# A change to a kernel

A Trainium2 kernel in raw Bass. Each change is traced through the code before it is run; then its result is given, and at the end why.

## The inputs

From the reference program:

~~~python
D_MODEL = 1024
BATCH = 1
SEQ = 1024
DEPTH = 1
HEAD_DIM = 64
SWA_HEADS = 8
SWA_KV_HEADS = 2
SWA_WINDOW = 128
DSA_HEADS = 8
DSA_KV_RANK = 128
IDX_HEADS = 8
IDX_DIM = 64
IDX_TOPK_MAX = 256
DSA_QBLOCK = 128
REL_BUCKETS = 32
REL_MAX_DIST = 128
N_SELF_HEADS = SWA_HEADS + DSA_HEADS
MEM_LEN = 256
MEM_HEADS = 4
MEM_HEAD_DIM = D_MODEL // MEM_HEADS
D_FF = 4 * D_MODEL
DN_ALPHA = (2.0 * DEPTH) ** 0.25
DN_BETA = (8.0 * DEPTH) ** -0.25
LN_EPS = 1e-5
NEG_INF = -1e30
IN_SPLITS = (SWA_HEADS * HEAD_DIM,
             SWA_KV_HEADS * HEAD_DIM,
             SWA_KV_HEADS * HEAD_DIM,
             DSA_HEADS * HEAD_DIM,
             DSA_KV_RANK,
             IDX_HEADS * IDX_DIM,
             IDX_DIM,
             IDX_HEADS)
D_IN = sum(IN_SPLITS)
MIX_WIDTH = (SWA_HEADS + DSA_HEADS) * HEAD_DIM
GRID_W = 64
CTX_LEN = 256
N_MIXERS = 2
M_HEADS = 4
M_DV = D_MODEL // M_HEADS
M_DK = M_DV // 2
M_CHUNK = 128
F_GROUPS = 8
F_GROUP_DIM = D_MODEL // F_GROUPS
def setup_inputs(seed=0):
    out = dict(first_inputs(seed))
    for name, value in second_inputs(seed + 1).items():
        if name != "x":
            out[name + "_2"] = value
    return out
def setup_inputs(seed=0):
    import zlib
    import numpy as np
    out = dict(_drawn_inputs(seed))
    spreads = {}
    factors = {'b_in': 4.199,
     'swa_sinks': 22.079,
     'dsa_kv_norm_g': 6.282,
     'idx_k_ln_g': 5.163,
     'idx_k_ln_b': 8.0,
     'b_o': 2.748,
     'xa_bq': 52.223,
     'xa_bkv': 4.273,
     'xa_bo': 2.711,
     'b_up': 3.939,
     'b_down': 2.961,
     'ffn_conv_b_2': 7.803}
    for name, (base, spread) in spreads.items():
        noise = np.random.default_rng([zlib.crc32(name.encode()), seed]).standard_normal(out[name].shape)
        drawn = base * np.exp(spread * noise) if base else spread * noise
        out[name] = __import__('jax').numpy.asarray(drawn.astype(out[name].dtype))
    for name, factor in factors.items():
        out[name] = (out[name] * factor).astype(out[name].dtype)
    return out
~~~

## The kernel

This version passes the check below. Parts that the changes do not touch are left out, as marked.

~~~python
from contextlib import ExitStack
import numpy as np
import concourse.bass as bass
from concourse import mybir
F32 = mybir.dt.float32
F32R = mybir.dt.float32r
BF16 = mybir.dt.bfloat16
ALU = mybir.AluOpType
ACT = mybir.ActivationFunctionType
AX = mybir.AxisListType
P = 128
D = 1024
T = 1024
NT = T // P
KC = D // P
# ... lines 16 to 44 left out
def bases(*stages):
    at, out = 0, {}
    for name, n in stages:
        out[name] = at
        at += n
    out["end"] = at
# ... lines 51 to 55 left out
TT = bases(("misc", 8), ("wo", 32), ("xv", 4), ("xo", 32), ("down", 128), ("ck", 2), ("cv", 4),
           ("mk", 8), ("mv", 16), ("mout", 32), ("down2", 96))
# ... lines 58 to 100 left out
def build_program(nc, I, out):
    with ExitStack() as ctx:
        def sb(name, shape, dt=F32):
            return ctx.enter_context(nc.sbuf_tensor(name, shape, dt))
        def sb_twice(name, shape):
            at = (nc.sbuf_base + 31) // 32 * 32
            t = sb(name, shape)
            assert nc.sbuf_base == at + 4 * int(np.prod(shape[1:]))
            return t, nc.alloc_sbuf_tensor_at(name + "_parts", shape, F32R, offset=at)
# ... lines 110 to 134 left out
        def view(base, at, shape):
            n = int(np.prod(shape))
            v = base[:, at:at + n]
# ... lines 138 to 204 left out
        WLO = [view(w, 0, (4 * BW,)) for w in WBr_f]
        WHI = [view(w, 4 * BW, (4 * BW,)) for w in WBr_f]
        X_HI = XT_r
# ... lines 208 to 211 left out
        X_LO3 = view(R_r, 0, (KC, T))
        X_LO0 = [view(R_r, at + k * T, (T,)) for at, ks in ((0, 4), (8192, 4)) for k in range(ks)]
        Q_HI, Q_LO = X_HI, X_LO1
        HALF = BW // 2
# ... lines 216 to 244 left out
        krow = view(Qf, 7 * T + BW, (BW,))
        MM = ROW[:, 0, :]
        SEL = view(ROWf, T, (2 * MH, P))
        KS = view(ROWf, 2 * T, (2, BW))
        DD = view(WB0f, 0, (2, BW))
        PP = DD
        WI = view(WB0f, 2048, (2, BW))
        QS = view(WB0f, 3072, (2, BW))
        qT = view(XRf, 0, (MH, T))
        kT = view(XRf, 4 * T, (MH, T))
        OB = [view(R, 15580, (DV,)), OB1[:, :]]
        WO_H = [WB1f[:, 2048 * i:2048 * i + 2048].rearrange("p (k n) -> p k n", k=KC) for i in range(2)]
        O_TILES = [4, 3, 5, 2, 6, 1, 7, 0]
        o_slots = [view(EX, DV * i, (DV,)) for i in range(16)] + [view(WB0f, 1024 + DV * i, (DV,)) for i in range(4)]
        def o_slot(h, m):
            if h < 2:
                return o_slots[2 * m + h]
            if h == 2:
                return o_slots[16 + m] if m < 4 else o_slots[m - 4]
            return o_slots[4 + m]
        def o_ready(h, m):
            return 4 * h + m // 2
        def o_used(h, m):
            return max(10 + m, o_ready(h, m) + 2)
# ... lines 269 to 274 stand in the diff
        TC = view(R, 12288, (2, T))
        cw = view(R, 14336, (4, 4))
        XS = view(R, 12288, (4, BW))
        S = {}
        def s(name):
            if name not in S:
                S[name] = sem(name)
            return S[name]
        f_ready, f_free, t_ready, t_free = s("f_ready"), s("f_free"), s("t_ready"), s("t_free")
        w_in = [s("w_in0"), s("w_in1")]
        u_ready, u_free = s("u_ready"), s("u_free")
        rows_in, cols_in, own_dve, own_act = s("rows_in"), s("cols_in"), s("own_dve"), s("own_act")
        def cols_of(w, a, b):
            return w[:, a:b].rearrange("(k p) n -> p k n", p=P)
        w_in_w = I["w_in"][0]
        fine = []
        blocks = []
        def block_of(pieces, done_sem, done_at):
            blocks.append((pieces, done_sem, done_at))
        for name, a in (("qa", 0), ("qb", 768), ("iq", 1408)):
            block_of([(0, BW, cols_of(w_in_w, a, a + BW))], f_ready, FT[name] + 8)
        block_of([(0, 256, cols_of(w_in_w, 512, 768)), (256, 384, cols_of(w_in_w, 1280, 1408)),
                  (384, 456, cols_of(w_in_w, 1920, 1992))], t_ready, TT["misc"] + 8)
        WO0 = len(blocks)
        def fine_blocks(w, sem_, at, tiles):
            for j in range(4):
                fine.append(len(blocks))
                block_of([cols_of(w, 256 * j, 256 * j + 256)], sem_, at + tiles * (j + 1))
        fine_blocks(I["w_o"][0], t_ready, TT["wo"], 8)
        for name, w, a0, n, ds_, tiles in (("xk", "xa_wkv", 0, 2, f_ready, 4), ("xv", "xa_wkv", D, 2, t_ready, 2)):
            for j in range(n):
                block_of([(0, BW, cols_of(I[w][0], a0 + BW * j, a0 + BW * j + BW))], ds_,
                         (FT if ds_ is f_ready else TT)[name] + tiles * (j + 1))
        XQ0 = len(blocks)
        fine_blocks(I["xa_wq"][0], f_ready, FT["xq"], 4)
        XO0 = len(blocks)
        fine_blocks(I["xa_wo"][0], t_ready, TT["xo"], 8)
        UP0 = len(blocks)
        N_UP = FF // BW
        for g in range(N_UP):
            for j in range(2):
                block_of([None, None], f_ready, FT["up"] + 8 * g + 4 * j + 4)
            for j in range(2):
                block_of([None], t_ready, TT["down"] + 16 * g + (8 * j + 8 if g < N_UP - 1 else 16))
        assert UP0 % 2 == 0
        M0 = len(blocks)
        m_w = I["m_in_w_2"][0]
        for name, a0, n, ds_, tiles in (("ck", 512, 1, t_ready, 2), ("cv", 1024, 2, t_ready, 2), ("mq", 0, 1, f_ready, 8),
                                        ("mk", 512, 1, t_ready, 8), ("mv", 1024, 2, t_ready, 8)):
            for j in range(n):
# ... lines 325 to 331 stand in the diff
        N_G = (N_CH - 6) // 4
        for n in (0, 3, 3, 1, 1) + (3, 3, 3, 3, 1, 1) * N_G + (3, 3, 3, 1, 1):
            block_of([None] * n, f_ready, 0)
        LOOP0, TAIL0 = G0 + 5, G0 + 5 + 6 * N_G
        assert 6 + 4 * N_G == N_CH and LOOP0 % 2 == 0
        def hidden_slot(c):
            return (c + 2) % 4
        F1, F2 = 12, 16 + 4 * N_UP
        LAST_TILES = [(t, j) for j in range(2) for t in range(4)] + [(t, j) for t in range(4, NT) for j in range(2)]
        LAST_ADDS = [range(5)] + [range(t + 4, t + 5) for t in range(1, 4)] + [range(2 * t, 2 * t + 2) for t in range(4, NT)]
        def split_count(b):
            return fine.index(b) + 1 + (4 * N_UP if b >= MO0 else 0)
        def loaded(b):
            return 16 * sum(len(p) for i, (p, _, _) in enumerate(blocks[:b + 1]) if i % 2 == b % 2)
        CTX_STEPS = [(c if d == 0 else 1 - c, d) for c in range(2) for d in range(2)]
        X_STEPS = [(c if d == 0 else NC - 1 - c, d) for c in range(NC) for d in range(2)]
        block = ctx.enter_context(nc.Block())
        @block.sync
        def _(sp):
            for t in range(NT):
                sp.dma_start(XR[:, t, :], I["x"][0, t * P:t * P + P, :]).then_inc(s(f"x_in{t}"), 16)
            def load(b):
                if b >= 2:
                    sp.wait_ge(blocks[b - 2][1], blocks[b - 2][2])
                if b in fine:
                    sp.dma_start(WRAW[b % 2].rearrange("p (k n) -> p k n", k=KC), blocks[b][0][0]).then_inc(w_in[b % 2], 16)
                    return
                for a, z, src in blocks[b][0]:
# ... lines 360 to 373 left out
            for n in range(NT):
                for j in range(ADA_N // ADA_W * n, ADA_N // ADA_W * (n + 1)):
                    if j >= 2:
                        sp.wait_ge(u_ready, UJ[("ada", j - 2)] + 1)
                    sp.dma_start(adaw[:, j % 2], cols_of(I["ada_w_2"][0], ADA_W * j, ADA_W * j + ADA_W)).then_inc(s(f"ada_in{j % 2}"), 16)
# ... lines 379 to 398 left out
            for gi in range(2):
                for d in range(2):
                    a = 3072 + 8 * d + 4 * gi
                    sp.dma_start(GW[:, :, 64 * gi + 32 * d:64 * gi + 32 * d + 4], cols_of(m_w, a, a + 4)).then_inc(s("gw_in"), 16)
# ... lines 403 to 405 left out
            with sp.Fori(0, N_UP) as g:
                for j in range(2):
                    sp.wait_ge(t_ready, g * 16 + (TT["down"] - 8 + 8 * j))
# ... lines 409 to 422 left out
            sp.wait_ge(blocks[M0 + 5][1], blocks[M0 + 5][2])
            for j in range(4):
                if j >= 2:
                    sp.wait_ge(s("o_pre"), 4 * j - 4)
                sp.dma_start(WO_H[j % 2], cols_of(m_w, 2048 + DV * j, 2304 + DV * j)).then_inc(s(f"wo_in{j % 2}"), 16)
# ... lines 428 to 434 left out
            for b in range(MO0, MO0 + 2):
                load(b)
            load_up(0, 0, G0_RAW, s("g0_in"))
            for b in range(MO0 + 2, MO0 + 4):
# ... lines 439 to 446 left out
            sp.wait_ge(t_ready, down0)
# ... lines 448 to 454 left out
            with sp.Fori(0, N_G) as g:
                sp.wait_ge(t_ready, g * 16 + (down0 + 8))
                load_up(g, 3, WRAW[0], w_in[0])
                sp.wait_ge(t_ready, g * 16 + (down0 + 16))
# ... lines 459 to 467 left out
            sp.wait_ge(t_ready, down0 + 16 * N_G + 8)
            load_up(N_G, 3, WRAW[0], w_in[0])
            sp.wait_ge(t_ready, down0 + 16 * N_G + 16)
# ... lines 471 to 483 left out
        def _(pe):
# ... lines 485 to 488 left out
            def bank_t(n):
                if n >= 4:
                    pe.wait_ge(t_free, n - 3)
                return PS[:, 4 + n % 4, :]
# ... lines 493 to 511 left out
            def gemm_t(n0, w, x=XT, tiles=NT, a=0, z=BW, kc=KC):
                for t in range(tiles):
                    o = bank_t(n0 + t)
# ... lines 515 to 517 left out
                    m.then_inc(t_ready, 1)
            def product(o, terms, first=True, last=True):
                for i, ((a_hi, a_lo), (b_hi, b_lo)) in enumerate(terms):
                    pe.matmul(o, lhsT=a_hi, rhs=b_hi, start=(first and i == 0), stop=False)
                    pe.matmul(o, lhsT=a_hi, rhs=b_lo, start=False, stop=False)
                    m = pe.matmul(o, lhsT=a_lo, rhs=b_hi, start=False, stop=(last and i == len(terms) - 1))
                return m
            def pair(v_hi, v_lo, *at):
                return v_hi[at], v_lo[at]
            W_UP = [[w[i].rearrange("p (k n) -> p k n", k=KC) for w in (WHI, WLO)] for i in range(2)]
            W_DOWN = [[w[i].rearrange("p (k n) -> p k n", k=4) for w in (WHI, WLO)] for i in range(2)]
            every = slice(None)
            def split_weights(b):
                pe.wait_ge(s("w_lo"), split_count(b))
                return W_UP[b % 2]
            def product_t(n0, b0, x_hi, x_lo, ready=None):
                for j in range(4):
                    w = split_weights(b0 + j)
                    for t in range(NT):
                        if j == 0 and ready:
                            ready(t)
                        product(bank_t(n0 + 8 * j + t)[:, 0:HALF], [(pair(x_hi, x_lo, every, k, slice(t * P, t * P + P)),
                                                                     pair(*w, every, k, every)) for k in range(KC)]).then_inc(t_ready, 1)
# ... lines 541 to 569 left out
            for h in range(NH):
                hp = slice(DH * (h % 2), DH * (h % 2) + DH)
# ... lines 572 to 584 left out
            def window_logits(m, e):
                o, c0 = shared(("a_log", m, e)), ORDER[m]
                lo, q = max(c0 - 1, 0), slice(c0 * P, c0 * P + P)
                width, r = (c0 + 1 - lo) * P, e % 2
                hp = slice(DH * r, DH * r + DH)
# ... lines 590 to 610 left out
            def index_dots(k, h, c):
                o, hp, b = shared(("ix", k, h, c)), slice(DH * (h % 2), DH * (h % 2) + DH), ORDER[k]
# ... lines 613 to 620 left out
            def latent_query(n, r):
                o, q, hp = shared(("query", n, r)), slice(ORDER[n] * P, ORDER[n] * P + P), slice(DH * r, DH * r + DH)
# ... lines 623 to 625 left out
            def sparse_logits(g):
# ... lines 627 to 632 left out
                L = (ORDER[n] + 1) * P
# ... lines 634 to 684 left out
            product_t(TT["wo"], WO0, Q_HI, Q_LO, lambda t: pe.wait_ge(s("q_lo"), t + 1))
# ... lines 686 to 699 left out
            for j in range(2):
                for j2 in (2 * j, 2 * j + 1):
                    w = split_weights(XQ0 + j2)
                    for f in range(2):
                        for h in range(2):
                            o = bank(FT["xq"] + 4 * j2 + 2 * f + h)
                            product(o, [(pair(*w, every, k, slice(f * P, f * P + P)),
                                         (X_HI[:, k, h * BW:h * BW + BW], X_LO0[k][:, h * BW:h * BW + BW])) for k in range(KC)]
# ... lines 708 to 744 left out
            product_t(TT["xo"], XO0, Q_HI, Q_LO)
            transposes("xt2", XR, s("ln_done"), lambda h: 2 * NT + 4 * h + 4)
            pe.wait_ge(f_free, FT["up"])
            def up1(g):
                for j in range(2):
                    pe.wait_ge(s("w_lo"), g * 4 + (F1 + 1 + j))
                    for f in range(2):
                        for h in range(2):
                            n = FT["up"] + 4 * j + 2 * f + h
                            pe.wait_ge(f_free, g * 8 + (n - 3))
                            product(PS[:, n % 4, :], [(pair(*W_UP[j], every, k, slice(f * P, f * P + P)),
                                                       pair(X_HI, X_LO1, every, k, slice(h * BW, h * BW + BW))) for k in range(KC)]
                                    ).then_inc(f_ready, 1)
            def down1(g, j, t, n):
                pe.wait_ge(t_free, g * 16 + (n - 3))
                product(PS[:, 4 + n % 4, :], [(pair(H_HI, H_LO, every, k, slice(t * P, t * P + P)),
                                               pair(*W_DOWN[j], every, k, every)) for k in range(4)]).then_inc(t_ready, 1)
# ... lines 762 to 769 left out
            G = N_UP - 1
# ... lines 771 to 889 left out
                m.then_inc(f_ready, 1)
                if n % 2 == 0 and n < 6:
                    begin_ctx(n // 2 + 1)
                state_ctx(n // 2, (2 * (n % 2), 2 * (n % 2) + 1))
            pe.wait_ge(s("m_w"), 4)
            pe.wait_ge(s("m_cu"), 16)
            gemm_t(TT["mk"], weights(M0 + 4))
            for h in range(MH):
                for half in range(2):
                    pe.wait_ge(t_free, TT["mk"] + 4 * half + 4)
                    o = bank(FT["kT"] + 2 * h + half)
                    for j in range(4):
                        m = pe.transpose(o[:, j * P:j * P + P], KK[:, 4 * half + j, h * P:h * P + P], ident[:, :])
                    m.then_inc(f_ready, 1)
            for j in range(2):
                gemm_t(TT["mv"] + 8 * j, weights(M0 + 5 + j))
            pe.wait_ge(f_free, FT["yT"])
            gate_columns(NC, 0, 1)
            pe.wait_ge(t_free, TT["mout"])
            pe.wait_ge(s("v_one"), 2)
            scan()
            pe.wait_ge(s("m_h"), 16)
            pe.wait_ge(s("m_cu"), 80)
# ... lines 913 to 919 stand in the diff
                for j in range(4):
                    m = pe.transpose(o[:, j * P:j * P + P], XN[:, 4 * h + j, k * P:k * P + P], ident[:, :])
                m.then_inc(f_ready, 1)
            def up2_tile(o, part, h, buf):
                return product(o, [(pair(*W_UP[buf], every, k, slice(part * P, part * P + P)),
                                    (X_HI[:, k, h * BW:h * BW + BW], X_LO2[h][:, k, :])) for k in range(KC)])
            def up2(g, c, buf, at):
                pe.wait_ge(s("w_lo"), g * 6 + at)
                for m_ in range(4):
                    n = FT["up2"] + 4 * c + m_
                    pe.wait_ge(f_free, g * 16 + (n - 3))
# ... lines 931 to 939 stand in the diff
                turn_rows(i)
            pe.wait_ge(s("w_lo"), F2 + 1)
            pe.wait_ge(s("xf_lo"), 8)
            first_up2(FT["xtf"] + XF_UP, 0, 0)
            for i in range(XF_UP, 16):
                turn_rows(i)
            first_up2(FT["up2"] + 1, 1, 0)
            pe.wait_ge(s("xf_lo"), 16)
            first_up2(FT["up2"] + 2, 0, 1)
            first_up2(FT["up2"] + 3, 1, 1)
            def terms2(t, ks, c0, buf):
                return [(pair(H_HI, H_LO, every, hidden_slot(c0 + k), slice(t * P, t * P + P)),
                         pair(*W_DOWN[buf], every, k, every)) for k in ks]
            def down2(g, c0, n_k, bufs, at, base):
                pe.wait_ge(s("hidden"), g * 4 + (c0 + n_k + 2))
                for j in range(2):
                    pe.wait_ge(s("w_lo"), g * 6 + (at + j))
                    for t in range(NT):
                        n = base + 8 * j + t
                        pe.wait_ge(t_free, g * 16 + (n - 3))
                        product(PS[:, 4 + n % 4, :], terms2(t, range(n_k), c0, bufs[j])).then_inc(t_ready, 1)
            for c in range(1, 3):
                up2(0, c, 1 - c % 2, F2 + c + 1)
# ... lines 963 to 973 left out
            for i in range(4):
                pe.wait_ge(t_free, base + i - 3)
                product(PS[:, 4 + (base + i) % 4, :], terms2(i, range(3), c0, 1), last=False)
            pe.wait_ge(s("hidden"), c0 + 6)
            for i, (t, j) in enumerate(LAST_TILES):
                o = PS[:, 4 + (base + i) % 4, :]
                if i < 4:
                    product(o, terms2(t, [3], c0, 1), first=False).then_inc(t_ready, 1)
# ... lines 982 to 985 left out
                product(o, terms2(t, range(4), c0, 1 - j)).then_inc(t_ready, 1)
        @block.scalar
        def _(act):
# ... lines 989 to 1002 left out
            def split(buf, at, width=4 * BW):
                act.wait_ge(w_in[buf], at)
                act.activation(WHI[buf][:, 0:width], WRAW[buf][:, 0:width], ACT.Copy).then_inc(s("w_hi"), 1)
            def split_block(b):
                split(b % 2, loaded(b))
            def empty_high(name, sem_, scale=lambda k: 1.0):
                for i in range(16):
                    n = FT[name] + i
                    act.wait_ge(f_ready, n + 1)
                    act.activation(X_HI[:, i % KC, BW * (i // KC):BW * (i // KC) + BW], PS[:, n % 4, :], ACT.Copy, scale=scale(i % KC)).then_inc(s(sem_), 1)
# ... lines 1013 to 1015 left out
            def layer_norm(i):
                for t in range(NT + 1):
                    if t < NT:
                        tile_root(i, t)
                    if t >= 1:
                        act.wait_ge(s("ln_half"), NT * i + t)
                        act.activation(XR[:, t - 1, :], XR[:, t - 1, :], ACT.Copy, scale=rs[:, t - 1:t]).then_inc(s("ln_scaled"), 1)
# ... lines 1023 to 1059 left out
            for h in range(2):
# ... lines 1061 to 1063 left out
                for kv in range(2):
                    for r in range(2):
                        mark(act.activation(kaT[DH * r:DH * r + DH, kv, a:z], kaS[DH * kv:DH * kv + DH, h, :], ACT.Copy))
# ... lines 1067 to 1074 left out
            act.wait_ge(t_ready, TT["misc"] + 8)
# ... lines 1076 to 1088 left out
            def empty_shared(job):
# ... lines 1090 to 1092 left out
                if kind == "a_t":
                    m, b = job[1:]
                    if ORDER[m] == 0:
                        ins = act.activation(PS_T[:, b % 2, 1:4:2, :], o.rearrange("p (a b c) -> p a b c", a=2, b=2)[:, :, 1, :], ACT.Copy)
                    else:
                        ins = act.activation(PS_T[:, b % 2, :, :].rearrange("p a b -> p (a b)"), o, ACT.Copy)
                elif kind == "a_out":
                    m, b = ORDER[job[1]], job[2]
                    ins = act.activation(Q[:, b, m * P:m * P + P], o[:, 0:P], ACT.Copy)
                elif kind == "query":
                    n, r = job[1:]
                    ins = act.activation(QL[:, r:NH:2, :], o.rearrange("p (a b) -> p a b", a=4), ACT.Copy, scale=DH ** -0.5)
                elif kind == "d_out":
                    n = ORDER[job[1]]
                    ins = act.activation(Q[:, 4:8, n * P:n * P + P], o.rearrange("p (a b) -> p a b", a=4), ACT.Copy)
# ... lines 1108 to 1114 left out
                else:
# ... lines 1116 to 1118 left out
                    ins = act.activation(modr[0:2, n % 2, ADA_W * part:ADA_W * part + ADA_W], o[0:2, 0:ADA_W], ACT.Copy)
                ins.then_inc(u_free, 1)
            L = (ORDER[1] + 1) * P
# ... lines 1122 to 1127 left out
            for n, i in A_SLOTS:
# ... lines 1129 to 1132 left out
                if 0 <= g - 1 < NH * NT:
                    h, L = (g - 1) % NH, (ORDER[(g - 1) // NH] + 1) * P
                    act.wait_ge(s("d_r"), g)
                    act.activation(LG[:, h % 2, 0:L], LG[:, h % 2, 0:L], ACT.Copy, scale=dend[:, h:h + 1]).then_inc(s("d_n"), 1)
                for place in ("first", "out", "query0"):
                    job(place)
                if 0 <= g < NH * NT:
                    L = (ORDER[n] + 1) * P
# ... lines 1141 to 1145 left out
                if 0 <= g - 1 < NH * NT:
# ... lines 1147 to 1150 left out
                    act.activation(PT[:, 8 * (h % 2):8 * (h % 2) + L // P, :].rearrange("p a b -> p (a b)"),
                                   PSf[:, 2048:2048 + L], ACT.Copy).then_inc(s("d_te"), 1)
                job("ix0")
                if 0 <= g - 2 < NH * NT:
# ... lines 1155 to 1158 left out
                    act.activation(OL[:, h, :], PS[:, 6, 0:P], ACT.Copy).then_inc(s("d_oe"), 1)
# ... lines 1160 to 1165 left out
            for t in range(NT):
                act.activation(Q_HI[:, :, t * P:t * P + P], Q[:, :, t * P:t * P + P], ACT.Copy).then_inc(s("q_hi"), 1)
# ... lines 1168 to 1188 left out
            for i in range(NT + 1):
                if i >= 1:
                    t = i - 1
                    act.wait_ge(s("x_t"), t + 1)
                    act.activation(XPT[:, t % 2, :], PSf[:, 2048 + 1024 * (t % 2):3072 + 1024 * (t % 2)], ACT.Copy).then_inc(s("x_te"), 1)
# ... lines 1194 to 1239 left out
            def gate_inputs(name, halves, width):
                act.wait_ge(s("gw_in"), 128)
                for h in range(halves):
                    n, at = FT[name] + h, slice(h * width, h * width + width)
                    act.wait_ge(f_ready, n + 1)
                    mark(act.activation(lf[0:GR, at], PS[64:GM, n % 4, 0:width], ACT.Copy))
                    empty(n, li[0:GR, at], bias=gb[0:GR, 0:1], width=width, rows=GR)
                    settled()
                    act.activation(lf[0:GR, at], lf[0:GR, at], ACT.Identity, bias=gb[0:GR, 1:2]).then_inc(s("g_in"), 1)
# ... lines 1249 to 1322 left out
                head_roots(k)
            act.wait_ge(s("o_y"), 1)
            load_rows2((ROW[:, 0, :], mods_d[0, 2 * D:3 * D]), (ROW[:, 1, :], I["ada_b_2"][0, 2 * D:3 * D]),
                       (ROW[:, 2, :], I["post_mix_g_2"][0]))
            split_block(MO0)
            empty_high("yT", "y_hi", scale=lambda k: cols[:, COLS["m_norm"][0] + k:COLS["m_norm"][0] + k + 1])
            for b in range(MO0 + 1, MO0 + 4):
                split_block(b)
            def new_rows(t):
                u = NT + t
                act.wait_ge(s("x_new"), t + 1)
                mark(act.activation(XN[:, t, :], XR[:, t, :], ACT.Square, accum_out=ve[:, u:u + 1]))
                settled()
                act.activation(sdv[:, u:u + 1], ve[:, u:u + 1], ACT.Sqrt, bias=eps_col, scale=1.0 / D).then_inc(s("x_sd"), 1)
            def scale_rows(t):
                act.wait_ge(s("x_rs"), t + 1)
                act.activation(XN[:, t, :], XR[:, t, :], ACT.Copy, scale=rs[:, NT + t:NT + t + 1]).then_inc(s("xn_act"), 1)
            def modulated(i):
                k, n = i % KC, FT["xtf"] + (i if i < XF_UP else i + 1)
                act.wait_ge(f_ready, n + 1)
                if i >= 4:
                    act.wait_ge(s("xf_lo"), i - 3)
                act.activation(XS[:, i % 4, :], PS[:, n % 4, :], ACT.Identity, bias=modc[:, 2, k:k + 1],
                               scale=modc[:, 3, k:k + 1]).then_inc(f_free, 1)
# ... lines 1347 to 1370 stand in the diff
                act.activation(dst[:, 0, BW * h:BW * h + BW], PS[:, n % 4, :], ACT.Copy).then_inc(f_free, 1)
            first_chunk2(FT["xtf"] + XF_UP, UU, 0)
            for i in range(XF_UP, 16):
                modulated(i)
            split(0, loaded(G0 + 1))
            for n, dst, h in ((1, GG, 0), (2, UU, 1), (3, GG, 1)):
                first_chunk2(FT["up2"] + n, dst, h)
            act.wait_ge(s("conv"), 1)
            act.activation(TC[:, 0, :], TC[:, 0, :], ACT.Silu).then_inc(s("silu"), 1)
            act.wait_ge(s("x_new"), NT)
            load_rows2((ROW[:, 0, :], mods_d[0, 5 * D:6 * D]), (ROW[:, 1, :], I["ada_b_2"][0, 5 * D:6 * D]),
                       (ROW[:, 2, :], I["post_ffn_g_2"][0]))
            def chunk2(g, c, split_next):
                act.wait_ge(s("hidden"), g * 4 + (c + 1))
                for m in range(4):
                    n = FT["up2"] + 4 * c + m
                    dst = (UU, GG)[m // 2]
                    act.wait_ge(f_ready, g * 16 + (n + 1))
                    act.activation(dst[:, c % 2, BW * (m % 2):BW * (m % 2) + BW], PS[:, n % 4, :], ACT.Copy).then_inc(f_free, 1)
                    if m == 1:
                        split_next()
                act.wait_ge(s("conv"), g * 4 + (c + 1))
                act.activation(TC[:, c % 2, :], TC[:, c % 2, :], ACT.Silu).then_inc(s("silu"), 1)
            chunk2(0, 1, lambda: split(1, loaded(G0 + 2)))
# ... lines 1395 to 1408 left out
        def _(dve):
# ... lines 1410 to 1462 left out
            for t in range(NT):
                n = TT["misc"] + t
                dve.wait_ge(t_ready, n + 1)
# ... lines 1466 to 1545 left out
            for n, i in A_SLOTS:
                g, m = NH * n + i, n + 1
                if 0 <= g < NH * NT:
                    b = ORDER[n]
                    L = (b + 1) * P
                    dve.wait_ge(s("d_l"), g + 1)
                    near = slice(max(b - 1, 0) * P, L)
                    pair = PSf[:, 1024 * (g % 2):1024 * (g % 2) + L]
                    dve.tensor_tensor(pair[:, near], pair[:, near], bias[:, NH + i, (P if b == 0 else 0):], ALU.add).then_inc(s("d_lb"), 1)
                if 0 <= g < NH * NT:
                    dve.wait_ge(s("d_lb"), g + 1)
                    dve.tensor_reduce(nmd[:, i:i + 1], pair, AX.X, ALU.max, negate=True).then_inc(s("d_m"), 1)
# ... lines 1558 to 1573 left out
            def x_low(name, sem_, dst, scale=None):
                for h in range(2):
                    v = slice(BW * h, BW * h + BW)
                    for k in range(KC):
                        n = FT[name] + KC * h + k
                        dve.wait_ge(s(sem_), KC * h + k + 1)
                        if scale is None:
                            dve.tensor_tensor(dst[k][:, v], PS[:, n % 4, :], X_HI[:, k, v], ALU.subtract).then_inc(f_free, 1)
                        else:
                            dve.scalar_tensor_tensor(dst[k][:, v], PS[:, n % 4, :], scale(k), X_HI[:, k, v], ALU.mult,
# ... lines 1584 to 1591 left out
            def add_tile(name, i, j, t):
                n = TT[name] + 8 * j + t
                dve.wait_ge(s("resid"), NT * i + t + 1)
                dve.wait_ge(t_ready, n + 1)
                v = XR[:, t, HALF * j:HALF * j + HALF]
                ins = dve.tensor_tensor(v, v, PS[:, 4 + n % 4, 0:HALF], ALU.add)
# ... lines 1598 to 1606 left out
            for j in range(2):
                for t in range(2):
                    n = TT["xv"] + 2 * j + t
                    dve.wait_ge(t_ready, n + 1)
# ... lines 1611 to 1614 left out
            for i in range(NT + 2):
# ... lines 1616 to 1621 left out
                if i >= 2:
# ... lines 1623 to 1625 left out
                    q = (slice(None), slice(None), slice(t * P, t * P + P))
# ... lines 1627 to 1670 left out
            def split_hidden(g):
                for m in range(8):
                    dve.wait_ge(s("squared"), g * 8 + (m + 1))
                    at = (slice(None), m // 2, slice(BW * (m % 2), BW * (m % 2) + BW))
                    dve.tensor_copy(H_HI[at], RU[:, m % 4, :]).then_inc(s("h_hi"), 1)
                    dve.wait_ge(s("h_hi"), g * 8 + (m + 1))
                    dve.tensor_tensor(H_LO[at], RU[:, m % 4, :], H_HI[at], ALU.subtract).then_inc(s("hidden1"), 1)
            def add_down(g, m):
                dve.wait_ge(t_ready, g * 16 + (TT["down"] + m + 1))
# ... lines 1680 to 1685 left out
            G = N_UP - 1
            split_hidden(G)
            def finish_down(t):
                at = TT["down"] + 16 * G
                for i, (t2, j) in enumerate(LAST_TILES):
                    if i not in LAST_ADDS[t]:
                        continue
                    dve.wait_ge(t_ready, at + i + 1)
                    v = XR[:, t2, BW * j:BW * j + BW]
                    dve.tensor_tensor(v, v, PS[:, 4 + (at + i) % 4, :], ALU.add).then_inc(t_free, 1)
                dve.wait_ge(t_free, at + LAST_ADDS[t][-1] + 1)
# ... lines 1697 to 1711 left out
            g = slice(0, GR)
# ... lines 1713 to 1734 left out
            def gates_max(steps, MM, first, last):
                for k in range(first, last, 2):
# ... lines 1737 to 1740 left out
                    for e, (c, d) in enumerate(steps[k:k + 2]):
# ... lines 1742 to 1747 left out
                        r = slice(32 * d, 32 * d + 4)
                        mark(dve.tensor_tensor(to, bb[r, last:last + 1], MM[r, last:last + 1], ALU.add))
                    settled()
            def gates_end(w, MM):
                mark(dve.tensor_tensor(tmp[g, 0:w], bb[g, 0:w], MM[g, 0:w], ALU.add))
                for d in range(2):
                    r = slice(32 * d, 32 * d + 4)
# ... lines 1755 to 1839 left out
            def head_stats(k):
# ... lines 1841 to 1848 left out
                u = slice(MH * t, MH * t + MH)
# ... lines 1850 to 1852 left out
            def head_rstd(k):
                u = slice(MH * O_TILES[k], MH * O_TILES[k] + MH)
# ... lines 1855 to 1873 left out
            def keys(name, dst, tiles):
                for t in range(tiles):
                    n = TT[name] + t
                    dve.wait_ge(t_ready, n + 1)
                    dve.scalar_tensor_tensor(dst[:, t, :], PS[:, 4 + n % 4, :], DK ** -0.5, krow, ALU.mult, ALU.add).then_inc(t_free, 1)
            def values(name, dst, tiles):
                for j in range(2):
                    for t in range(tiles):
                        n = TT[name] + tiles * j + t
                        dve.wait_ge(t_ready, n + 1)
# ... lines 1884 to 1895 left out
                if i == 0:
                    gates_sum(1, T, X_STEPS)
                elif i == 1:
                    gates_max(X_STEPS, MM, 0, 8)
                elif i == 2:
                    gates_max(X_STEPS, MM, 8, 16)
                else:
                    gates_end(T, MM)
            keys("mk", KK, NT)
            values("mv", VV, NT)
            gate_columns(NC, 0, 1)
            scan()
            gate_bias(15)
            head_stats(7)
            for k in (6, 7):
                head_rstd(k)
                apply_gates(10 + k)
            def gate_row(rows_at):
                dve.wait_ge(rows2_v, rows_at)
                mark(dve.tensor_tensor(ROW[:, 0, :], ROW[:, 0, :], ROW[:, 1, :], ALU.add))
                settled()
                mark(dve.tensor_tensor(ROW[:, 0, :], ROW[:, 0, :], ROW[:, 2, :], ALU.mult))
                settled()
            def branch_scale(i, t):
# ... lines 1920 to 1926 stand in the diff
                mark(dve.bn_stats(st[:, 4 * t + j, :], Q[:, t, at]))
            def branch_stats(t):
                settled()
                mark(dve.bn_aggr(mv[:, t, :], stf[:, 24 * t:24 * t + 24]))
                settled()
                mark(dve.tensor_tensor(ve[:, t:t + 1], mv[:, t, 0:1], mv[:, t, 0:1], ALU.mult))
                settled()
                dve.scalar_tensor_tensor(ve[:, t:t + 1], ve[:, t:t + 1], RMS_EPS, mv[:, t, 1:2], ALU.add, ALU.add).then_inc(s("st_v0"), 1)
            def new_rstd(t):
                dve.wait_ge(s("x_sd"), t + 1)
                dve.reciprocal(rs[:, NT + t:NT + t + 1], sdv[:, NT + t:NT + t + 1]).then_inc(s("x_rs"), 1)
            def scale_rows(t):
                dve.wait_ge(s("x_rs"), t + 1)
                dve.tensor_scalar(XN[:, t, :], XR[:, t, :], rs[:, NT + t:NT + t + 1], None, ALU.mult).then_inc(s("xn_dve"), 1)
            def split_columns(i):
                h, k = i // KC, i % KC
                hi = X_HI[:, k, BW * h:BW * h + BW]
                dve.wait_ge(f_free, FT["xtf"] + (i if i < XF_UP else i + 1) + 1)
                if h == 1 and i % 2 == 1:
                    dve.wait_ge(s("xf_hia"), k // 2 + 1)
                else:
                    mark(dve.tensor_copy(hi, XS[:, i % 4, :]))
# ... lines 1949 to 1975 stand in the diff
                split_columns(i)
            dve.wait_ge(s("xf_lo"), 16)
            def rows_of(v):
                return v.rearrange("p (a b) -> p a b", b=GRID)
            def add_down2(g, n, t, j):
                dve.wait_ge(t_ready, g * 16 + (n + 1))
                v = Q[:, t, BW * j:BW * j + BW]
                dve.tensor_tensor(v, v, PS[:, 4 + n % 4, :], ALU.add).then_inc(t_free, 1)
            def convolve2(g, c):
                dve.wait_ge(f_free, g * 16 + (FT["up2"] + 4 * c + 4))
                k = cw[:, c % 4, :]
                src, dst = rows_of(GG[:, c % 2, :]), rows_of(TC[:, c % 2, :])
                dve.tensor_scalar(dst, src, k[:, 1:2], k[:, 3:4], ALU.mult, ALU.add).then_inc(s("taps"), 1)
                dve.wait_ge(s("taps"), g * 8 + (2 * c + 1))
                dve.scalar_tensor_tensor(dst[:, :, 1:], src[:, :, :-1], k[:, 0:1], dst[:, :, 1:], ALU.mult, ALU.add).then_inc(s("taps"), 1)
                dve.wait_ge(s("taps"), g * 8 + (2 * c + 2))
                dve.scalar_tensor_tensor(dst[:, :, :-1], src[:, :, 1:], k[:, 2:3], dst[:, :, :-1], ALU.mult, ALU.add).then_inc(s("conv"), 1)
            def split_hidden2(g, c):
                at = hidden_slot(c)
                dve.wait_ge(s("gated"), g * 4 + (c + 1))
                dve.tensor_copy(H_HI[:, at, :], TC[:, c % 2, :]).then_inc(s("h2_hi"), 1)
                dve.wait_ge(s("h2_hi"), g * 4 + (c + 1))
                dve.tensor_tensor(H_LO[:, at, :], TC[:, c % 2, :], H_HI[:, at, :], ALU.subtract).then_inc(s("hidden"), 1)
# ... lines 1999 to 2030 left out
        def _(pool):
# ... lines 2032 to 2036 left out
            def low(buf, at, width=4 * BW):
                pool.wait_ge(s("w_hi"), at)
                pool.tensor_tensor(WLO[buf][:, 0:width], WRAW[buf][:, 0:width], WHI[buf][:, 0:width], ALU.subtract).then_inc(s("w_lo"), 1)
# ... lines 2040 to 2061 left out
            for t in range(NT):
                pool.wait_ge(s("q_hi"), t + 1)
                v = (slice(None), slice(None), slice(t * P, t * P + P))
# ... lines 2065 to 2115 left out
                pool.tensor_tensor(KSc[:, i % 2, :].rearrange("p (a b) -> p a b", a=MH), KX[:, c, :].rearrange("p (a b) -> p a b", a=MH),
                                   over_last(COL[:, c, 2, 32 * d:32 * d + 4], DK), ALU.mult).then_inc(s("m_ks"), 1)
            pool.wait_ge(s("m_d"), 16)
            pool.wait_ge(s("m_cu"), 16)
            pool.memset(VV[:, :, :, DV:V1], 1.0).then_inc(s("v_one"), 1)
            pool.wait_ge(s("g_c"), 2)
            pool.wait_ge(t_free, TT["mout"])
            for j, (c, d) in enumerate(X_STEPS):
                i = 4 + j
                pool.wait_ge(s("m_d"), 4 * i - 4)
                pool.tensor_tensor(KS[:, i % 2, :].rearrange("p (a b) -> p a b", a=MH), KK[:, c, :].rearrange("p (a b) -> p a b", a=MH),
                                   over_last(COL[:, c, 2, 32 * d:32 * d + 4], DK), ALU.mult).then_inc(s("m_ks"), 1)
                pool.wait_ge(s("m_w"), i + 1)
                if j >= 2:
                    pool.wait_ge(s("m_n"), j - 1)
                pool.tensor_tensor(QS[:, j % 2, :].rearrange("p (a b) -> p a b", a=MH), qT[:, :, c * P:c * P + P],
                                   WI[:, i % 2, :].rearrange("p (a b) -> p a b", a=MH), ALU.mult).then_inc(s("m_qs"), 1)
            def add_branch(i, tiles):
                for t in tiles:
                    pool.wait_ge(s("b_norm"), NT * i + t + 1)
                    pool.tensor_tensor(XR[:, t, :], XR[:, t, :], Q[:, t, :], ALU.add).then_inc(s("x_new"), 1)
            for b in range(MO0, MO0 + 4):
                low_block(b)
            pool.wait_ge(s("x_back"), 32)
# ... lines 2140 to 2148 stand in the diff
            low(0, F2 + 2)
            pool.wait_ge(f_ready, FT["xtf"] + 17)
            pool.memset(Q[:, :, :], 0.0).then_inc(s("y_zero"), 1)
            gate2(0, 0)
            low(1, F2 + 3)
            gate2(0, 1)
            low(0, F2 + 4, 2 * BW)
            gate2(0, 2)
            low(1, F2 + 5, 2 * BW)
            W0 = F2 + 5
            with pool.Fori(0, N_G) as g:
                low(0, g * 6 + (W0 + 1))
                for c in range(3, 7):
                    low(c % 2, g * 6 + (W0 + c - 1))
                    gate2(g, c)
                low(1, g * 6 + (W0 + 6))
            W0 += 6 * N_G
            low(0, W0 + 1)
            for c in range(3):
                low(1 - c % 2, W0 + 2 + c)
                gate2(N_G, 3 + c)
            low(0, W0 + 5)
            pool.wait_ge(s("x_back2"), 16)
            add_branch(1, range(NT))
# ... lines 2173 to 2208 left out
~~~

## The check

Each version is built for the chip and then run in the instruction-level simulator with its race detector on. The run must end, and the outputs must be finite and agree with the reference within bounds. A version can fail by a data race, a semaphore race, a deadlock, NaN or inf, wrong values, a read of memory that it has not written, or a refusal by the build. The simulator fills memory that was never written with NaN and refuses most reads of bytes that still belong to an earlier tile.

## Change 1, to the kernel above

~~~diff
--- before.py
+++ after.py
@@ -269,6 +269,8 @@
         XN = Q
         eps_col = view(R, 15563, (1,))
         XF_UP = 12
+        def out_at(j, t):
+            return 8 * j + t if j < 2 else 14 + 2 * t + j
         G0_RAW = view(R, 8192, (4 * BW,))
         UU = view(R, 8192, (2, T))
         GG = view(R, 10240, (2, T))
@@ -325,7 +327,9 @@
                 block_of([(0, BW, cols_of(m_w, a0 + BW * j, a0 + BW * j + BW))], ds_,
                          (FT if ds_ is f_ready else TT)[name] + tiles * (j + 1))
         MO0 = len(blocks)
-        fine_blocks(I["m_out_w_2"][0], t_ready, TT["mout"], 8)
+        for j in range(4):
+            fine.append(len(blocks))
+            block_of([cols_of(I["m_out_w_2"][0], HALF * j, HALF * j + HALF)], t_ready, TT["mout"] + (8 * (j + 1) if j < 2 else 32))
         G0 = len(blocks)
         assert G0 % 2 == 1
         N_CH = FF2 // P
@@ -913,7 +917,14 @@
             pe.wait_ge(s("o_pre"), 16)
             transposes("yT", Q, s("o_y"), lambda h: 1)
             pe.wait_ge(f_free, FT["xtf"])
-            product_t(TT["mout"], MO0, X_HI, X_LO3)
+            def out_tile(j, t):
+                product(bank_t(TT["mout"] + out_at(j, t))[:, 0:HALF],
+                        [(pair(X_HI, X_LO3, every, k, slice(t * P, t * P + P)), pair(*W_UP[(MO0 + j) % 2], every, k, every))
+                         for k in range(KC)]).then_inc(t_ready, 1)
+            for j in range(2):
+                split_weights(MO0 + j)
+                for t in range(NT):
+                    out_tile(j, t)
             def turn_rows(i):
                 h, k = i // KC, i % KC
                 o = bank(FT["xtf"] + (i if i < XF_UP else i + 1))
@@ -931,9 +942,15 @@
                     up2_tile(PS[:, n % 4, :], m_ // 2, m_ % 2, buf).then_inc(f_ready, 1)
             def first_up2(n, part, h):
                 up2_tile(bank(n), part, h, 1).then_inc(f_ready, 1)
-            pe.wait_ge(s("xn_act"), 4)
-            for i in range(8):
-                turn_rows(i)
+            for t in range(NT):
+                for j in (2, 3):
+                    if t == 0:
+                        split_weights(MO0 + j)
+                    out_tile(j, t)
+                if t in (5, 6):
+                    pe.wait_ge(s("xn_act"), 4)
+                    for i in range(4 * t - 20, 4 * t - 16):
+                        turn_rows(i)
             pe.wait_ge(s("xn_act"), 6)
             pe.wait_ge(s("xn_dve"), 2)
             for i in range(8, XF_UP):
@@ -1347,24 +1364,21 @@
                 if i >= 8 and i % 2 == 1:
                     act.wait_ge(f_free, n + 1)
                     act.activation(X_HI[:, k, BW:2 * BW], XS[:, i % 4, :], ACT.Copy).then_inc(s("xf_hia"), 1)
-            act.wait_ge(s("g0_in"), 48)
-            act.wait_ge(t_ready, TT["mout"] + 24)
-            act.activation(WHI[1][:, :], G0_RAW, ACT.Copy).then_inc(s("w_hi"), 1)
             act.wait_ge(s("eps_ok"), 1)
             for t in range(NT):
                 tile_root(4, t)
                 if t >= 2:
                     new_rows(t - 2)
-                if t >= 3:
-                    scale_rows(t - 3)
-            modulated(0)
-            modulated(1)
+                    scale_rows(t - 2)
+                if t >= 6:
+                    for i in range(4 * t - 24, 4 * t - 20):
+                        modulated(i)
+            act.wait_ge(s("g0_in"), 48)
+            act.wait_ge(t_ready, TT["mout"] + 32)
+            act.activation(WHI[1][:, :], G0_RAW, ACT.Copy).then_inc(s("w_hi"), 1)
             new_rows(6)
-            scale_rows(5)
-            modulated(2)
-            modulated(3)
             new_rows(7)
-            for i in range(4, XF_UP):
+            for i in range(8, XF_UP):
                 modulated(i)
             def first_chunk2(n, dst, h):
                 act.wait_ge(f_ready, n + 1)
@@ -1920,7 +1934,7 @@
                 tile_rstd(i, t)
                 dve.scalar_tensor_tensor(Q[:, t, :], Q[:, t, :], rs[:, t:t + 1], ROW[:, 0, :], ALU.mult, ALU.mult).then_inc(s("b_norm"), 1)
             def copy_out(j, t):
-                n, at = TT["mout"] + 8 * j + t, slice(HALF * j, HALF * j + HALF)
+                n, at = TT["mout"] + out_at(j, t), slice(HALF * j, HALF * j + HALF)
                 dve.wait_ge(t_ready, n + 1)
                 dve.tensor_copy(Q[:, t, at], PS[:, 4 + n % 4, 0:HALF]).then_inc(t_free, 1)
                 dve.wait_ge(t_free, n + 1)
@@ -1949,27 +1963,24 @@
                     settled()
                 dve.tensor_tensor(X_LO2[h][:, k, :], XS[:, i % 4, :], hi, ALU.subtract).then_inc(s("xf_lo"), 1)
             x_low("yT", "y_hi", [X_LO3[:, k, :] for k in range(KC)], scale=lambda k: cols[:, COLS["m_norm"][0] + k:COLS["m_norm"][0] + k + 1])
-            for j in range(3):
+            for j in range(2):
                 for t in range(NT):
                     copy_out(j, t)
             gate_row(80)
             for t in range(NT):
-                copy_out(3, t)
+                for j in (2, 3):
+                    copy_out(j, t)
                 branch_stats(t)
                 branch_scale(4, t)
-                if t >= 3:
-                    new_rstd(t - 3)
-            new_rstd(5)
-            for i in (0, 1):
-                split_columns(i)
+                if t >= 2:
+                    new_rstd(t - 2)
+                if t >= 6:
+                    for i in range(4 * t - 24, 4 * t - 20):
+                        split_columns(i)
             new_rstd(6)
             scale_rows(6)
-            for i in (2, 3):
-                split_columns(i)
             new_rstd(7)
             scale_rows(7)
-            for i in range(4, 8):
-                split_columns(i)
             dve.wait_ge(s("x_out2"), 16 * (NT // 2))
             dve.wait_ge(s("xn_act"), 4)
             for i in range(8, 16):
@@ -2140,9 +2151,9 @@
             pool.memset(eps_col, RMS_EPS).then_inc(s("eps_ok"), 1)
             for i in range(2):
                 pool.memset(R[:, 14400 + i:14401 + i], 0.0).then_inc(s("hidden"), 1)
+            add_branch(0, range(NT))
             pool.wait_ge(s("w_hi"), F2 + 1)
             pool.tensor_tensor(WLO[1][:, :], G0_RAW, WHI[1][:, :], ALU.subtract).then_inc(s("w_lo"), 1)
-            add_branch(0, range(NT))
             def gate2(g, c):
                 pool.wait_ge(s("silu"), g * 4 + (c + 1))
                 pool.tensor_tensor(TC[:, c % 2, :], TC[:, c % 2, :], UU[:, c % 2, :], ALU.mult).then_inc(s("gated"), 1)
~~~

### Trace

1. Hunks in order.
 - `out_at(j, t)`: a new numbering of the 32 output tiles.
 - `block_of` for MO0..MO0+3: done counts on `t_ready` become mout+8, +16, +32, +32.
 - PE: `product_t` becomes `out_tile`, j = 0, 1 first (banks 4 to 7, `t_ready`, `w_lo`).
 - PE: j = 2, 3 interleaved per t, with `turn_rows(0..7)` placed after t = 5 and t = 6 (banks 0 to 3, `f_ready`, `xn_act`).
 - ACT: `scale_rows(t - 2)`, `modulated(0..7)` inside the loop; the G0 high split moves down and waits for mout+32.
 - DVE `copy_out`: index through `out_at`.
 - DVE: the copies, statistics, `new_rstd` and `split_columns(0..7)` interleave (X_HI, X_LO2[0], XS).
 - Pool: `add_branch(0, range(NT))` goes before the G0 low split.

2. Numbering. j=0 gives 0..7, j=1 gives 8..15. `14 + 2 * t + j` gives 16, 17 at t=0; 24, 25 at t=4; 30, 31 at t=7. PE issues in exactly this order. DVE copies j=0, j=1, then (2,t),(3,t): the same order. `bank_t` for n=16 waits for 13 frees, so the earlier user of that bank is evacuated; the same holds to n=31. `dve.wait_ge(t_free, n + 1)` also counts in this order. Closed.

3. Weight buffers. `assert G0 % 2 == 1` and G0 = MO0+4 make MO0 odd: j=0 and j=2 use buffer 1, j=1 and j=3 use buffer 0. Both second blocks are read until t=7, so both are done at 32. Is WHI[1] overwritten too soon by G0? ACT now has `act.wait_ge(t_ready, TT["mout"] + 32)`, and the Skill page on TensorE states that matmuls complete in program order. WLO[1] is written by Pool after `w_hi` reaches F2+1, which follows that wait. MO0+2 itself loads after `blocks[b - 2]`, count mout+8, the end of j=0. MO0+3 follows mout+16 in the same way. At t=0 `split_weights(MO0 + j)` waits before each first use. Closed.

4. Deadlock at t=5. PE issues tiles 26, 27, then waits for `xn_act` 4. ACT at t=5 runs `tile_root(4,5)`, which can be served by DVE statistics of tile 5; these need only tiles 26, 27, already issued. ACT then does `new_rows(3)` (needs `x_new` 4, hence `b_norm` of tile 3), giving `x_sd` 4. DVE at t=5 reaches `new_rstd(3)`, giving `x_rs` 4, and ACT's `scale_rows(3)` gives `xn_act` 4. Pool must not stand at the G0 split: `add_branch` is now ahead of that wait. `turn_rows(0..3)` then fill four f banks whose previous users were freed by `pe.wait_ge(f_free, FT["xtf"])`. Closed.

5. Deadlock at t=6. PE issues 28, 29, then `turn_rows(4..7)`, which need the frees from `modulated(0..3)`. ACT at t=6 reaches these after `tile_root(4,6)`, `new_rows(4)` and `scale_rows(4)`. The last needs `x_rs` 5; DVE issues `new_rstd(4)` before its splits at t=6. `modulated(0..3)` have no `xf_lo` wait. DVE's `split_columns(0..3)` then raise `xf_lo` to 4. PE goes on to tiles 30, 31. Closed.

6. Deadlock at t=7 and the tail. ACT `modulated(4..7)` need `xf_lo` 1..4, available from t=6, and `turn_rows(4..7)`, issued before tiles 30, 31. DVE does `new_rstd(5)` before `split_columns(4..7)`, so ACT's `scale_rows(5)` is served first. After the loop ACT waits for `g0_in` and 32 tiles, splits, then does `new_rows(6)` and `new_rows(7)`. DVE answers with `new_rstd`, `scale_rows(6)` and `scale_rows(7)`, giving `xn_dve` 2. PE then turns rows 8..11 and ACT meets them with `range(8, XF_UP)`. `new_rows(7)` precedes `modulated(8)`, so no cycle arises. Pool supplies the G0 `w_lo` once all branches are added. Closed.

7. XN is Q. ACT writes XN tile t only after `x_new` t+1, when Pool has read Q tile t. The Square output and the scaled output cover the same tile, but `scale_rows` waits for `x_rs`, which follows `x_sd`, which follows the settled Square. Later `copy_out` calls write other tiles of Q. `turn_rows(0..7)` read only tiles 0..3, covered by `xn_act` 4. Closed.

8. X_HI. `split_columns(0..3)` write `X_HI[:, k, 0:512]` while PE may run tiles 30, 31, which read columns 896..1023. Tiles of tokens 0..3 ended at n=23; DVE has itself waited for `t_ready` past that. The ranges are disjoint, so the early write of X_HI is safe. `split_columns(8..)`, which write the upper half of the even columns, come after DVE has copied tile 31; the odd ones are written by ACT's `modulated`, after its wait for mout+32. Closed.

9. X_LO2[0]. Could its early write hit X_LO3, that is R 0..8191, while tiles 30, 31 still read tokens 896..1023 of every k? A contiguous (KC, BW) view inside that range would collide: k=1 would cover elements 512..1023. The definition of X_LO2 is in left-out lines. The printed constraints bear on it. H_HI and H_LO, 4096 elements each, serve both feed-forwards under the same names, XR holding the residual in the first and Q the accumulated output in the second. UU, GG and TC take R 8192..14335. That suggests H fills R 0..8191. X_LO2[1] appears to lie in the spilled half of XR, given `x_out2` and `xn_act` 4 before the upper splits. X_LO2[0] would then be outside R's low part. This is an inference and remains the open point.

10. XS at R 12288..14335. `modulated(0)` writes it at t=6 instead of after the loop. X_LO3 ends at 8191 and G0_RAW at 10239, so neither overlaps. Slot reuse is guarded by `act.wait_ge(s("xf_lo"), i - 3)`. DVE reads a slot after the matching `f_free`. Closed.

11. PSUM banks. Outputs use banks 4 to 7, turns use 0 to 3, so interleaving shares no bank. No accumulation group is split: each `out_tile` starts and stops its own. Closed.

12. Counters. `w_hi` and `w_lo` keep their sequence: four MO blocks, then G0 (F2+1), then `low(0, F2 + 2)`. `xf_lo`, `x_rs` and `xn_act` still rise in tile order on one engine each. Closed.

13. Weighing. Counts, banks and waits close on every schedule traced. The riskiest new access is the split during tile 7's product. For X_HI it is closed by the `BW * h` column range; for X_LO2[0] only the space layout argues for it. No fault follows from the printed lines, so the forecast is that the version passes, the residual risk being a data race on X_LO3.

Verdict before the run: it passes the check (chance of passing: 72 in 100).

### Result

The version passed the check. It also gave the right result on a Trainium2 chip.

## Why change 1 passed

A near version deadlocked:

~~~text
DeadlockException: Deadlock detected!
simulate(): machine quiescent with 69 timeline(s) still parked — deadlock:
  core 0 I-12949: parked on SemWait { wait: SyncWait { sync_type: semaphore, id: 199, ant_name: Some("st_v0"), wait_mode: sem_ge_imm, wait_value: Some(40), wait_reg: None }, receive_overhead_ns: 8 }
  core 0 I-17008: parked on SemWait { wait: SyncWait { sync_type: semaphore, id: 102, ant_name: Some("t_ready"), wait_mode: sem_ge_imm, wait_value: Some(265), wait_reg: None }, receive_overhead_ns: 7 }
[cut]
~~~

From that version to this one:

~~~diff
--- before.py
+++ after.py
@@ -948,7 +948,7 @@
                         split_weights(MO0 + j)
                     out_tile(j, t)
-                if t == 6:
+                if t in (5, 6):
                     pe.wait_ge(s("xn_act"), 4)
-                    for i in range(8):
+                    for i in range(4 * t - 20, 4 * t - 16):
                         turn_rows(i)
             pe.wait_ge(s("xn_act"), 6)
@@ -1371,16 +1371,13 @@
                     new_rows(t - 2)
                     scale_rows(t - 2)
-            for i in range(2):
-                modulated(i)
+                if t >= 6:
+                    for i in range(4 * t - 24, 4 * t - 20):
+                        modulated(i)
             act.wait_ge(s("g0_in"), 48)
             act.wait_ge(t_ready, TT["mout"] + 32)
             act.activation(WHI[1][:, :], G0_RAW, ACT.Copy).then_inc(s("w_hi"), 1)
-            for i in (2, 3):
-                modulated(i)
             new_rows(6)
-            modulated(4)
-            modulated(5)
             new_rows(7)
-            for i in range(6, XF_UP):
+            for i in range(8, XF_UP):
                 modulated(i)
             def first_chunk2(n, dst, h):
@@ -1978,12 +1975,11 @@
                 if t >= 2:
                     new_rstd(t - 2)
-            for i in range(6):
-                split_columns(i)
+                if t >= 6:
+                    for i in range(4 * t - 24, 4 * t - 20):
+                        split_columns(i)
             new_rstd(6)
             scale_rows(6)
             new_rstd(7)
             scale_rows(7)
-            for i in (6, 7):
-                split_columns(i)
             dve.wait_ge(s("x_out2"), 16 * (NT // 2))
             dve.wait_ge(s("xn_act"), 4)
~~~

The new order could most easily have closed a cycle between PE, ACT and DVE over tile 7. PE issues `turn_rows(4..7)` before output tiles 30 and 31, and each turn reuses an f bank that `modulated(0..3)` must free. Those calls must therefore not stand behind anything that needs tile 7.

The line that keeps this right is ACT's `if t >= 6:` with `modulated(i)` for 0..3 at t=6, after `tile_root(4, 6)` and before `tile_root(4, 7)`.

The near version placed `modulated(0)` after the whole ACT loop, while PE ran `turn_rows` 0..7 at t=6. The message fits:
- `st_v0` 40 is NT·4+8, the wait of `tile_root(4, 7)`.
- `TT["mout"]` is 234, so `t_ready` 265 is DVE's `copy_out(2, 7)` with n = 234+30.

PE's entry is not in the printed part, but its place follows: the DVE wait shows that tile 30 was not done, and between tiles 29 and 30 PE has only `xn_act` 4, which ACT had already given, and the turns. `turn_rows(4)` is the first turn that needs a bank freed by `modulated`. The cycle is: tile 30 stands behind `turn_rows(4)` in PE's queue, that turn waits for a freed f bank, that bank for `modulated(0)`, that call for the statistics of tile 7, and those for tiles 30 and 31.

The deciding rule comes from the code: each queue is met in order, so the consumer that frees a bank must precede any wait on work queued behind the turn that reuses that bank. The message confirms it.

The trace in hindsight. The forecast was right. Step 5 decided it: `turn_rows(4..7)` "need the frees from `modulated(0..3)`", which ACT reaches at t=6 after `tile_root(4,6)`. Step 6 completed the order for t=7 and the tail.

The numbers recount: `xf_lo` 1..4 for `modulated(4..7)`, 13 frees for n=16, tiles 16 to 23 for tokens 0..3, columns 896..1023 for t=7.

Step 12 is wrong in one detail: `xf_lo` does not rise "in tile order"; `split_columns` raises it per column index i. Its order on one engine stands.

Step 9 rested on left-out definitions of `X_LO2`, H_HI and H_LO and on a guess at the layout. The passing race detector and the chip result settle that doubt for this version, though the addresses stay unprinted.

To carry over. When PE work that recycles PSUM banks is moved between output tiles, check that the ACT calls freeing those banks stand before any ACT wait that depends on the tiles PE issues later.
